# A change to a kernel

A Trainium2 kernel in Tile for eight cores. Each change is traced through the code before it is run; then its result is given, and at the end why.

## The inputs

From the reference program:

~~~python
D_MODEL = 1024
BATCH = 1
SEQ = 256
DEPTH = 1
GRID_W = 64
MEM_LEN = 256
MEM_HEADS = 4
MEM_HEAD_DIM = 128
HEAD_DIM = 64
NA_HEADS = 8
NA_WIN_ROWS = 8
NA_WIN_COLS = 16
DIL_GROUPS = ((128, 1), (512, 4), (2048, 16))
DIL_HEADS_PER_GROUP = 4
DIL_HEADS = DIL_HEADS_PER_GROUP * len(DIL_GROUPS)
DIL_BLOCK = 128
T5_BUCKETS = 32
T5_MAX_DIST = 1024
N_EXPERTS = 32
TOP_K = 4
D_FF = D_MODEL
SWIGLU_ALPHA = 1.702
SWIGLU_LIMIT = 7.0
MOE_BLOCK = 128
RMS_EPS = 1e-6
NEG_INF = -1e30
N_BRANCH = 3
WIDTH_A = NA_HEADS * HEAD_DIM
WIDTH_B = DIL_HEADS * HEAD_DIM
WIDTH_B_OUT = DIL_HEADS_PER_GROUP * HEAD_DIM
WIDTH_C = MEM_HEADS * MEM_HEAD_DIM
IN_COLS = 3 * WIDTH_A + 3 * WIDTH_B + WIDTH_C + N_BRANCH * D_MODEL
kernel_name = "hybrid_gated_na_dilated_mem_moe_encoder"
_drawn_inputs = setup_float32
def setup_float32(seed: int = 0) -> dict:
    key = jax.random.key(0)
    ks = jax.random.split(key, 24)
    f32 = jnp.float32
    nrm = lambda k, shape, s: jax.random.normal(k, shape, f32) * s
    L = DEPTH
    return {
        "x": nrm(ks[0], (BATCH, SEQ, D_MODEL), 1.0),
        "mem": nrm(ks[1], (BATCH, MEM_LEN, D_MODEL), 1.0),
        "attn_norm_g": 1.0 + nrm(ks[2], (L, D_MODEL), 0.02),
        "mem_norm_g": 1.0 + nrm(ks[3], (L, D_MODEL), 0.02),
        "w_in": nrm(ks[4], (L, D_MODEL, IN_COLS), D_MODEL ** -0.5),
        "w_mem_kv": nrm(ks[5], (L, D_MODEL, 2 * WIDTH_C), D_MODEL ** -0.5),
        "na_rpb": nrm(ks[6], (L, NA_HEADS, 2 * NA_WIN_ROWS - 1, 2 * NA_WIN_COLS - 1), 0.2),
        "t5_rel_bias": nrm(ks[7], (T5_BUCKETS, DIL_HEADS), 0.2),
        "w_branch_a": nrm(ks[8], (L, WIDTH_A, D_MODEL), WIDTH_A ** -0.5),
        "w_branch_b": nrm(ks[9], (L, WIDTH_B_OUT, D_MODEL), WIDTH_B_OUT ** -0.5),
        "w_branch_c": nrm(ks[10], (L, WIDTH_C, D_MODEL), WIDTH_C ** -0.5),
        "w_out": nrm(ks[11], (L, D_MODEL, D_MODEL), D_MODEL ** -0.5),
        "ffn_norm_g": 1.0 + nrm(ks[12], (L, D_MODEL), 0.02),
        "router_w": nrm(ks[13], (L, D_MODEL, N_EXPERTS), D_MODEL ** -0.5),
        "router_b": nrm(ks[14], (L, N_EXPERTS), 0.01),
        "expert_w_gate_up": nrm(ks[15], (L, N_EXPERTS, D_MODEL, 2 * D_FF), D_MODEL ** -0.5),
        "expert_b_gate_up": nrm(ks[16], (L, N_EXPERTS, 2 * D_FF), 0.02),
        "expert_w_down": nrm(ks[17], (L, N_EXPERTS, D_FF, D_MODEL), D_FF ** -0.5),
        "expert_b_down": nrm(ks[18], (L, N_EXPERTS, D_MODEL), 0.02),
        "final_norm_g": 1.0 + nrm(ks[19], (D_MODEL,), 0.02),
    }
def setup_float32(seed=0):
    import zlib
    import numpy as np
    out = dict(_drawn_inputs(seed))
    spreads = {}
    factors = {'mem_norm_g': 5.021,
     'expert_b_gate_up': 5.124,
     'expert_b_down': 5.932,
     'final_norm_g': 8.055,
     'na_rpb': 2.867,
     't5_rel_bias': 6.426,
     'router_b': 3.416}
    for name, (base, spread) in spreads.items():
        noise = np.random.default_rng([zlib.crc32(name.encode()), seed]).standard_normal(out[name].shape)
        drawn = base * np.exp(spread * noise) if base else spread * noise
        out[name] = __import__('jax').numpy.asarray(drawn.astype(out[name].dtype))
    for name, factor in factors.items():
        out[name] = (out[name] * factor).astype(out[name].dtype)
    return out
def setup_inputs():
    return {k: jnp.asarray(v).astype(jnp.bfloat16) for k, v in setup_float32(0).items()}
~~~

## The kernel

This version passes the check below. Parts that the changes do not touch are left out, as marked.

~~~python
import math
import numpy as np
import concourse.bass as bass
from concourse import mybir
from concourse.kernels.custom_comms.mesh import tile_mesh_einops_device
bf = mybir.dt.bfloat16
f32 = mybir.dt.float32
ACT = mybir.ActivationFunctionType
ALU = mybir.AluOpType
AX = mybir.AxisListType
ALL = [list(range(8))]
NEG = -1e30
EPS = 1e-6
CAP = 64
def input_shard_spec():
    a = ("core_a", "core_b", "hbm")
    return {
        "expert_w_gate_up": (None, a, None, None),
        "expert_w_down": (None, a, None, None),
        "expert_b_gate_up": (None, a, None),
        "expert_b_down": (None, a, None),
        "w_branch_a": (None, None, a),
        "w_branch_b": (None, None, a),
        "w_branch_c": (None, None, a),
        "w_out": (None, a, None),
    }
def _t5_tables():
    d = np.arange(-255, 257)
    n = np.abs(d)
    nf = np.maximum(n, 1).astype(np.float32)
    large = 8 + (np.log(nf / 8) / math.log(1024 / 8) * 8).astype(np.int32)
    large = np.minimum(large, 15)
    bucket = np.where(d > 0, 16, 0) + np.where(n < 8, n, large)
    onehot = (np.arange(32)[:, None] == bucket[None, :]).astype(np.float32)
    valid = np.stack([n <= 64, d % 4 == 0, d % 16 == 0])
    mask = np.where(valid, 0.0, NEG).astype(np.float32)
    return onehot, mask
def kernel(tc, ins, outs):
    nc = tc.nc
    import ml_dtypes
    V, S_, T, G, Y = nc.vector, nc.scalar, nc.tensor, nc.gpsimd, nc.sync
# ... lines 42 to 45 left out
    vd = nc.dram_tensor("t5_diag", [3, 512], bf)
# ... lines 47 to 52 left out
    DC, DR = mybir.DependencyClass, mybir.DependencyReason
    chain = []
    cost = []
    FLIGHT = 3.1
    def sdma(o, i, penalty=1.0):
        ins_ = Y.dma_start(out=o, in_=i)
        if chain:
            tc.add_manual_dep(ins_.ins, chain[-1].ins.name, info(DC.NoSync, DR.DATA), reason="order")
# ... lines 61 to 65 left out
        if n > 0:
            tc.add_manual_dep(ins_.ins, chain[n - 1].ins.name, info(DC.Sync, DR.DATA), reason="throttle")
        chain.append(ins_)
        cost.append(mine)
        return ins_
    def coll(o, i, stream=None, **kw):
        tile_mesh_einops_device(tc, o, i, replica_groups=ALL, stream=stream, **kw)
    AG = "R (b p) f -> S (R p) b f"
    A2A = "R (S p) b f -> S (b p) R f"
    from contextlib import ExitStack
    with ExitStack() as top:
        LL = top.enter_context(tc.sbuf_pool(name="ll", bufs=1))
        W0 = top.enter_context(tc.sbuf_pool(name="w0", bufs=1))
        mhalf = LL.tile([128, 2], f32, name="mhalf")
        V.memset(mhalf[:], -0.5)
        def rsq(o, i):
            n, m = o.shape
            V.tensor_scalar(o, i, 1.0 / 1024, EPS, op0=ALU.mult, op1=ALU.add)
            G.tensor_tensor(o, o, mhalf[0:n, 0:m], op=ALU.pow)
        ident = LL.tile([128, 128], bf, name="ident")
        tri = LL.tile([128, 128], bf, name="tri")
        ones = LL.tile([128, 128], bf, name="ones")
        iot = LL.tile([128, 1, CAP], f32, name="iot")
        V.memset(ones[:], 1.0)
        G.affine_select(out=ident[:], in_=ones[:], pattern=[[1, 128]], compare_op=ALU.is_equal, fill=0.0, base=0, channel_multiplier=-1)
        G.affine_select(out=tri[:], in_=ones[:], pattern=[[1, 128]], compare_op=ALU.is_gt, fill=0.0, base=0, channel_multiplier=-1)
        rev = LL.tile([128, 128], bf, name="rev")
        G.affine_select(out=rev[:], in_=ones[:], pattern=[[1, 128]], compare_op=ALU.is_equal, fill=0.0, base=-127, channel_multiplier=1)
        blk = LL.tile([128, 4, 32], f32, name="blk")
        blk0 = LL.tile([128, 32], f32, name="blk0")
# ... lines 96 to 98 left out
        xo = LL.tile([128, 256], bf, name="xo")
        gff = LL.tile([128, 256], bf, name="gff")
        gfi = LL.tile([128, 256], bf, name="gfi")
        x2 = LL.tile([128, 256], f32, name="x2")
        rw = LL.tile([128, 8, 32], bf, name="rw")
        rb = LL.tile([1, 32], bf, name="rb")
        brow = LL.tile([128, 128], bf, name="brow")
        bdn = LL.tile([4, 1024], bf, name="bdn")
        V.memset(brow[:], 0.0)
        hall = LL.tile([128, 8, 256], bf, name="hall")
        wall = LL.tile([128, 2, 32], bf, name="wall")
        wgu = [None] * 4
        wdn = [None] * 4
        for e in range(2):
            wgu[e] = W0.tile([128, 8, 2048], bf, name=f"wgu{e}")
            wdn[e] = W0.tile([128, 8, 1024], bf, name=f"wdn{e}")
        def expert_loads(e, gu=None, dn=None):
            gu = wgu[e] if gu is None else gu
            dn = wdn[e] if dn is None else dn
# ... lines 118 to 128 left out
            return todo
        def load_expert(e, between=()):
            between = list(between)
            for o, i in expert_loads(e):
                sdma(o, i)
                if between:
                    between.pop(0)()
            assert not between
        RR = top.enter_context(tc.sbuf_pool(name="rr", bufs=1))
        class _P1:
            off = 0
            def tile(self, shape, dt, name):
                n = int(np.prod(shape[1:])) * (4 if dt == f32 else 2)
                n = (n + 31) // 32 * 32
                t = RR.tile(shape, dt, name=name, offset=self.off)
                self.off += n
                assert self.off <= 49152
                return t
        P1 = _P1()
        with tc.sbuf_pool(name="p2", bufs=1) as P2, tc.psum_pool(name="ps", bufs=4) as PS:
            def psf(name="ps"):
                return PS.tile([128, 1024], f32, name=name, tag="ps")
            def psb(name="psb"):
                return PS.tile([128, 2048], bf, name=name, tag="ps")
            rx = P2.tile([128, 8, 256], bf, name="rx")
            wA = P2.tile([128, 4, 128], bf, name="wA")
            wB = P2.tile([128, 4, 128], bf, name="wB")
            wC = P2.tile([128, 4, 128], bf, name="wC")
            wo = P2.tile([128, 1024], bf, name="wo")
            tg = P2.tile([128, 3, 256], f32, name="tg")
            biasA = P2.tile([128, 2, 256], bf, name="biasA")
            biasB = P2.tile([128, 3, 256], bf, name="biasB")
            qc = P2.tile([128, 2, 128], bf, name="qc")
            mkT = P2.tile([128, 2, 256], bf, name="mkT")
            mv = P2.tile([128, 2, 128], bf, name="mv")
            qz = P2.tile([128, 5, 128], bf, name="qz")
            V.memset(qz[:], 0.0)
            V.memset(wB[:], 0.0)
            if True:
                xt = P1.tile([128, 2, 1024], bf, name="xt")
                mt = P1.tile([128, 2, 1024], bf, name="mt")
                asrc = RR.tile([128, 8, 256], bf, name="asrc", offset=0)
                mTl = RR.tile([128, 8, 256], bf, name="mTl", offset=4096)
                hT = P1.tile([128, 8, 256], bf, name="hT")
                hTl = P1.tile([128, 8, 256], bf, name="hTl")
                mT = P1.tile([128, 8, 256], bf, name="mT")
                rxb = P1.tile([128, 256], f32, name="rxb")
                rmb = P1.tile([128, 256], f32, name="rmb")
                cf = P1.tile([128, 256], f32, name="cf")
                idf = P1.tile([128, 128], f32, name="idf")
                onf = P1.tile([128, 128], f32, name="onf")
                dg = P1.tile([128, 128], f32, name="dg")
                wq = P1.tile([128, 8, 512], bf, name="wq")
                wqc = P1.tile([128, 8, 128], bf, name="wqc")
                wmk = P1.tile([128, 8, 128], bf, name="wmk")
                wmv = P1.tile([128, 8, 128], bf, name="wmv")
                wg = P1.tile([128, 8, 384], bf, name="wg")
                gx = P1.tile([128, 8], bf, name="gx")
                gm = P1.tile([128, 8], bf, name="gm")
                gxf = P1.tile([128, 8], f32, name="gxf")
                gmf = P1.tile([128, 8], f32, name="gmf")
                t5 = P1.tile([32, 12], bf, name="t5")
                t5s = P1.tile([32, 3], bf, name="t5s")
                oh = P1.tile([32, 512], bf, name="oh")
                mk3 = P1.tile([3, 512], bf, name="mk3")
                vsb = P1.tile([3, 512], bf, name="vsb")
# ... lines 195 to 204 left out
                rpb = ins["na_rpb"]
                def strip(h, rr):
                    off = (jp + 4 * h) * 465 + (6 + rr) * 31 - 48 - hf * 62
                    ap = bass.AP(rpb, off, [[1, 64], [31, 4], [1, 64]])
                    sdma(biasA[64 * rr:64 * rr + 64, h, :].rearrange("p (r c) -> p r c", c=64), ap)
# ... lines 210 to 230 left out
                small = [
# ... lines 232 to 241 left out
                    lambda: sdma(brow[0:64, :], ins["expert_b_gate_up"][0].rearrange("e (m f) -> (e m) f", f=128)),
                    lambda: sdma(bdn[:], ins["expert_b_down"][0]),
                ]
                load_expert(0, small)
                load_expert(1)
                for rr in range(2):
                    pr = slice(64 * rr, 64 * rr + 64)
                    for h in range(2):
                        b4 = biasA[pr, h, :].rearrange("p (r c) -> p r c", c=64)
                        G.affine_select(out=b4[:, :, 0:48], in_=b4[:, :, 0:48], pattern=[[0, 4], [1, 48]], compare_op=ALU.is_ge, fill=NEG, base=8 - 63, channel_multiplier=1)
                        G.affine_select(out=b4[:, :, 16:64], in_=b4[:, :, 16:64], pattern=[[0, 4], [-1, 48]], compare_op=ALU.is_gt, fill=NEG, base=8 - 16 + 63, channel_multiplier=-1)
                V.tensor_copy(idf[:], ident[:])
                V.tensor_copy(onf[:], ones[:])
                V.tensor_copy(gxf[:], gx[:])
                V.tensor_copy(gmf[:], gm[:])
                def stats_T(src, hi, lo, gf, rb_, nm):
                    ss = P1.tile([128, 2], f32, name=f"ss{nm}")
                    r = P1.tile([128, 2], f32, name=f"r{nm}")
                    sq = psf("sq")
                    pt = psb("pt" + nm)
                    for t in range(2):
                        S_.activation(sq[:], src[:, t, :], ACT.Square, accum_out=ss[:, t:t + 1])
                        for k in range(8):
                            T.transpose(pt[:, k * 256 + 128 * t:k * 256 + 128 * t + 128], src[:, t, :].rearrange("p (c k) -> p k c", k=8)[:, k, :], ident[:])
                    p8 = pt[:].rearrange("p (k f) -> p k f", k=8)
                    for k in range(0, 8, 2):
                        V.tensor_tensor(hi[:, k:k + 1, :], p8[:, k:k + 1, :], gf[:, k:k + 1].unsqueeze(2).to_broadcast([128, 1, 256]), op=ALU.mult)
                        S_.activation(hi[:, k + 1, :], p8[:, k + 1, :], ACT.Copy, scale=gf[:, k + 1:k + 2])
                    rsq(r[:], ss[:])
                    pr_ = psf("prb")
                    for t in range(2):
                        V.tensor_scalar(dg[:], idf[:], r[:, t:t + 1], None, op0=ALU.mult)
                        T.matmul(pr_[:, 128 * t:128 * t + 128], lhsT=onf[:], rhs=dg[:], start=True, stop=True)
                    V.tensor_copy(rb_[:], pr_[:, 0:256])
                    def low():
                        for k in range(8):
                            V.scalar_tensor_tensor(lo[:, k, :], p8[:, k, :], gf[:, k:k + 1], hi[:, k, :], op0=ALU.mult, op1=ALU.subtract)
                    return r, low
                rx_, lowx = stats_T(xt, hT, hTl, gxf, rxb, "x")
                wq5 = wq[:].rearrange("p k (c j d) -> p k j c d", c=2, j=4)
                for jj in range(2):
                    pq = psf("pq")
                    for j2 in range(2):
                        j = 2 * jj + j2
                        o = pq[:, 512 * j2:512 * j2 + 256]
                        for k in range(8):
                            for c in range(2):
                                T.matmul(o[64 * c:64 * c + 64], lhsT=wq5[:, k, j, c], rhs=hT[:, k, :], start=(k == 0), stop=(k == 7))
                        V.tensor_tensor(asrc[:, 2 * j, :], o, rxb[:], op=ALU.mult)
                        S_.activation(asrc[:, 2 * j + 1, :], asrc[:, 2 * j, :], ACT.Copy)
                coll(rx[:], asrc[:], stream="p", rearrange="R p S f -> S p R f")
                lowx()
                rm_, lowm = stats_T(mt, mT, mTl, gmf, rmb, "m")
                lowm()
                pc = psf("pc")
                for k in range(8):
                    T.matmul(pc[:, 0:256], lhsT=wqc[:, k, :], rhs=hT[:, k, :], start=(k == 0), stop=False)
                for k in range(8):
                    T.matmul(pc[:, 0:256], lhsT=wqc[:, k, :], rhs=hTl[:, k, :], start=False, stop=(k == 7))
                hsq = bass.ds(vhalf * 128, 128)
                V.scalar_tensor_tensor(cf[:, 0:128], pc[:, hsq], 128 ** -0.5, rxb[:, hsq], op0=ALU.mult, op1=ALU.mult)
                V.tensor_copy(qc[:, 0, ::-1], cf[:, 0:128])
                V.tensor_tensor(qc[:, 1, ::-1], cf[:, 0:128], qc[:, 0, ::-1], op=ALU.subtract)
                for k in range(8):
                    T.matmul(pc[:, 512:768], lhsT=wmk[:, k, :], rhs=mT[:, k, :], start=(k == 0), stop=False)
                for k in range(8):
                    T.matmul(pc[:, 512:768], lhsT=wmk[:, k, :], rhs=mTl[:, k, :], start=False, stop=(k == 7))
                V.tensor_tensor(cf[:], pc[:, 512:768], rmb[:], op=ALU.mult)
                V.tensor_copy(mkT[:, 0, :], cf[:])
                V.tensor_tensor(mkT[:, 1, :], cf[:], mkT[:, 0, :], op=ALU.subtract)
                pm = psf("pm")
                for t in range(2):
                    for k in range(8):
                        T.matmul(pm[:, 512 * t:512 * t + 128], lhsT=mT[:, k, 128 * t:128 * t + 128], rhs=wmv[:, k, :], start=(k == 0), stop=(k == 7))
                    V.tensor_scalar(mv[:, t, :], pm[:, 512 * t:512 * t + 128], rm_[:, t:t + 1], None, op0=ALU.mult)
                pg = psf("pg")
                for b in range(3):
                    for k in range(8):
                        T.matmul(pg[:, 256 * b:256 * b + 256], lhsT=wg[:, k, 128 * b:128 * b + 128], rhs=hT[:, k, :], start=(k == 0), stop=(k == 7))
                V.tensor_tensor(tg[:], pg[:, 0:768].rearrange("p (b f) -> p b f", b=3), rxb[:].unsqueeze(1).to_broadcast([128, 3, 256]), op=ALU.mult)
                S_.activation(tg[:].rearrange("p b f -> p (b f)"), tg[:].rearrange("p b f -> p (b f)"), ACT.Tanh, scale=0.5)
            wgu[2] = RR.tile([128, 8, 2048], bf, name="wgu2", offset=0)
            wdn[2] = RR.tile([128, 8, 1024], bf, name="wdn2", offset=32768)
            load_expert(2)
            dh = 0.125
            hs = bass.ds(vhalf * 128, 128)
            V.tensor_scalar(qz[0:64, 0, ::-1], rx[0:64, 0, hs], dh, None, op0=ALU.mult)
            V.tensor_scalar(qz[64:128, 1, ::-1], rx[64:128, 0, hs], dh, None, op0=ALU.mult)
            V.tensor_scalar(qz[64:128, 2, ::-1], rx[0:64, 3, hs], dh, None, op0=ALU.mult)
            V.tensor_scalar(qz[0:64, 3, ::-1], rx[64:128, 3, hs], dh, None, op0=ALU.mult)
            V.tensor_scalar(qz[64:128, 4, ::-1], rx[0:64, 4, hs], dh, None, op0=ALU.mult)
            s1 = psf("s1")
            s2 = psf("s2")
            for h in range(2):
                o = s1[:, 256 * h:256 * h + 256]
                T.matmul(o, lhsT=ident[:], rhs=biasA[:, h, :], start=True, stop=False)
                T.matmul(o, lhsT=qz[:, h, :], rhs=rx[:, 1, :], start=False, stop=True)
            for i, (a, b) in enumerate(((0, 0), (0, 1), (1, 0))):
                T.matmul(s1[:, 512:768], lhsT=qc[:, a, :], rhs=mkT[:, b, :], start=(i == 0), stop=(i == 2))
            for g in range(3):
# ... lines 342 to 344 left out
            nm = P2.tile([128, 4], f32, name="nm")
            z = P2.tile([128, 4], f32, name="z")
            rz = P2.tile([128, 4], f32, name="rz")
            p = P2.tile([128, 6, 256], bf, name="p", tag="A")
            pT = P2.tile([128, 12, 128], bf, name="pT", tag="B")
            vs = P2.tile([128, 3, 2, 128], bf, name="vs")
# ... lines 351 to 383 left out
            pay = P2.tile([128, 384], bf, name="pay")
            ag = P2.tile([128, 8, 384], bf, name="ag")
            V.memset(pay[64:128, 256:384], 0.0)
            V.tensor_copy(pay[:, 0:256], po[:, 0:256])
            S_.activation(pay[0:64, 256:384], po[0:64, 512:640], ACT.Copy)
            coll(ag[:], pay[:], stream="a", repeat="R p f -> S p R f")
            py = psf("py")
            for b, (wt, lo) in enumerate(((wA, 0), (wB, 256), (wC, 128))):
                for j in range(4):
                    T.matmul(py[:, 256 * b:256 * b + 256], lhsT=wt[:, j, :], rhs=ag[:, 2 * j:2 * j + 2, lo:lo + 128], start=(j == 0), stop=(j == 3))
            ym = P2.tile([128, 3, 256], f32, name="ym")
            mg = P2.tile([128, 256], bf, name="mg")
            V.scalar_tensor_tensor(ym[:].rearrange("p b f -> p (b f)"), tg[:].rearrange("p b f -> p (b f)"), 1.0, py[:, 0:768], op0=ALU.add, op1=ALU.mult)
            V.tensor_tensor(ym[:, 0, :], ym[:, 0, :], ym[:, 1, :], op=ALU.add)
            tp = "c (S a p) -> c S a p"
            V.tensor_tensor(mg[:].rearrange("c (a S p) -> c S a p", S=8, a=2), ym[:, 0, :].rearrange(tp, S=8, a=2), ym[:, 2, :].rearrange(tp, S=8, a=2), op=ALU.add)
            dsb = P2.tile([128, 4, 2, 256], bf, name="dsb", tag="B")
            for a in range(2):
                pd = psf("pd")
                for h in range(2):
                    T.matmul(pd[:, 512 * h:512 * h + 512], lhsT=mg[:, 128 * a:128 * a + 128], rhs=wo[:, 512 * h:512 * h + 512], start=True, stop=True)
# ... lines 405 to 409 left out
            dl = P2.tile([128, 8, 256], bf, name="dl")
            coll(dl[:], dsb[:].rearrange("p q a f -> p (q a) f"), stream="d", rearrange=A2A, sizes={"b": 8})
            ss = P2.tile([128, 1], f32, name="ss2")
            r2 = P2.tile([128, 1], f32, name="r2")
            hx = P2.tile([128, 256], f32, name="hx")
            hp = P2.tile([128, 256], bf, name="hp")
            lo_ = P2.tile([128, 256], bf, name="lo_")
            hTr = P2.tile([128, 16, 32], bf, name="hTr")
# ... lines 418 to 435 left out
            lg = P2.tile([32, 32], f32, name="lg")
            t8 = P2.tile([32, 8], f32, name="t8")
            nm2 = P2.tile([32, 1], f32, name="nm2")
            ex = P2.tile([32, 32], f32, name="ex")
            hw = P2.tile([32, 32], bf, name="hw")
            sm = P2.tile([32, 1], f32, name="sm")
# ... lines 442 to 449 left out
        M = top.enter_context(tc.sbuf_pool(name="moe", bufs=1, reuse_waits="tile"))
        MB = top.enter_context(tc.sbuf_pool(name="moe2", bufs=2, reuse_waits="tile"))
        PY = top.enter_context(tc.psum_pool(name="py", bufs=1))
        PG = top.enter_context(tc.psum_pool(name="pg", bufs=2))
        py = [PY.tile([128, 1024], f32, name=f"py{a}") for a in range(2)]
        wl = M.tile([128, 2, 4], f32, name="wl")
        mk = M.tile([128, 2, 4], bf, name="mk")
        wb = M.tile([128, 2, 4], bf, name="wb")
        wT = M.tile([4, 2, 128], bf, name="wT")
        posm = M.tile([128, 8], f32, name="posm")
        V.tensor_copy(wb[:], wall[:, :, bass.ds(vpid * 4, 4)])
        V.tensor_scalar(mk[:], wb[:], 0.0, None, op0=ALU.is_gt)
        V.tensor_copy(wl[:], wb[:])
        pp = PG.tile([128, 512], f32, name="ppos", tag="pg")
        T.matmul(pp[:, 0:4], lhsT=tri[:], rhs=mk[:, 0, :], start=True, stop=True)
        T.matmul(pp[:, 4:8], lhsT=tri[:], rhs=mk[:, 1, :], start=True, stop=False)
        T.matmul(pp[:, 4:8], lhsT=ones[:], rhs=mk[:, 0, :], start=False, stop=True)
        V.scalar_tensor_tensor(posm[:], mk[:].rearrange("p a e -> p (a e)"), -1000.0, pp[:, 0:8], op0=ALU.mult, op1=ALU.add)
        pw0 = PY.tile([128, 1024], bf, name="pw0", tag="dn")
        for a in range(2):
            T.transpose(pw0[0:4, 128 * a:128 * a + 128], wb[:, a, :], ident[:])
        V.tensor_copy(wT[:].rearrange("p a f -> p (a f)"), pw0[0:4, 0:256])
        for a in range(2):
            for h in range(2):
                T.matmul(py[a][:, 512 * h:512 * h + 512], lhsT=wT[:, a, :], rhs=bdn[:, 512 * h:512 * h + 512], start=True, stop=False)
        def dispatch(es, r, Sx, Sw, hg, swT):
            n = len(es)
            sel = slice(es[0], es[0] + n)
            pos = posm[:].rearrange("p (a e) -> p a e", a=2)[:, :, sel]
            wgt = wl[:, :, sel]
            for a in range(2):
                V.tensor_tensor(Sx[:, a], pos[:, a].unsqueeze(2).to_broadcast([128, n, CAP]), iot[:, r, :].unsqueeze(1).to_broadcast([128, n, CAP]), op=ALU.is_equal)
            nk = 512 // (CAP * n)
            for kk in range(0, 8, nk):
                ph = PG.tile([128, 512], f32, name="ph", tag="pg")
                for k in range(kk, kk + nk):
                    for a in range(2):
                        T.matmul(ph[:, CAP * n * (k - kk):CAP * n * (k - kk + 1)], lhsT=hall[:, 2 * (k // 2) + a, 128 * (k % 2):128 * (k % 2) + 128], rhs=Sx[:, a].rearrange("p e s -> p (e s)"), start=(a == 0), stop=(a == 1))
                hgo = hg[:, kk:kk + nk].rearrange("p k e s -> p (k e s)")
                if (kk // nk) % 2 == 0:
                    V.tensor_copy(hgo, ph[:])
                else:
                    S_.activation(hgo, ph[:], ACT.Copy)
            for a in range(2):
                V.tensor_tensor(Sw[:, a], Sx[:, a], wgt[:, a].unsqueeze(2).to_broadcast([128, n, CAP]), op=ALU.mult)
            pw = PY.tile([128, 1024], bf, name="pw", tag="tr")
            for e in range(n):
                for a in range(2):
                    T.transpose(pw[0:CAP, (2 * e + a) * 128:(2 * e + a) * 128 + 128], Sw[:, a, e, :], ident[:])
            V.tensor_copy(swT[:].rearrange("p e a t -> p (e a t)"), pw[0:CAP, 0:256 * n])
        def gate_up(e, W, x):
            aT = MB.tile([128, 8, CAP], bf, name="aT")
            for hh in range(2):
                pgu = PG.tile([128, 512], f32, name="pgu", tag="pg")
                for mm in range(4):
                    m = 4 * hh + mm
                    for g in range(2):
                        o = pgu[:, 256 * g + CAP * mm:256 * g + CAP * mm + CAP]
                        c = 16 * e + 8 * g + m
                        T.matmul(o, lhsT=brow[:], rhs=ident[:, c:c + 1].to_broadcast([128, CAP]), start=True, stop=False)
                        for k in range(8):
                            T.matmul(o, lhsT=W[:, k, 1024 * g + 128 * m:1024 * g + 128 * m + 128], rhs=x[:, k, :], start=False, stop=(k == 7))
                gc = MB.tile([128, 256], f32, name="gc")
                th = MB.tile([128, 256], f32, name="th")
                uc = MB.tile([128, 256], f32, name="uc")
                V.tensor_scalar(gc[:], pgu[:, 0:256], 7.0, None, op0=ALU.min)
                S_.activation(th[:], gc[:], ACT.Tanh, scale=0.851)
                V.tensor_scalar(uc[:], pgu[:, 256:512], 7.0, -7.0, op0=ALU.min, op1=ALU.max)
                V.scalar_tensor_tensor(th[:], th[:], 1.0, gc[:], op0=ALU.add, op1=ALU.mult)
                V.scalar_tensor_tensor(aT[:, 4 * hh:4 * hh + 4, :].rearrange("p m s -> p (m s)"), uc[:], 1.0, th[:], op0=ALU.add, op1=ALU.mult)
            return aT
        def combine(ysb, sw, last, hs=(0, 1)):
            for h in hs:
                for a in range(2):
                    T.matmul(py[a][:, 512 * h:512 * h + 512], lhsT=sw[:, a, :], rhs=ysb[:, 512 * h:512 * h + 512], start=False, stop=last)
        def expert(e, W, D, x, sw):
            aT = gate_up(e, W, x)
            pd = PY.tile([128, 512], f32, name="pd", tag="dn")
            for m in range(8):
                for k in range(8):
                    T.matmul(pd[:, CAP * m:CAP * m + CAP], lhsT=D[:, k, 128 * m:128 * m + 128], rhs=aT[:, k, :], start=(k == 0), stop=(k == 7))
            yT = MB.tile([128, 8, CAP], bf, name="yT")
            S_.activation(yT[:].rearrange("p m s -> p (m s)"), pd[:], ACT.Copy, scale=0.5)
            pt = PY.tile([128, 1024], bf, name="pt", tag="tr")
            for m in range(8):
                T.transpose(pt[0:CAP, 128 * m:128 * m + 128], yT[:, m, :], ident[:])
            ysb = MB.tile([CAP, 1024], bf, name="ysb")
            V.tensor_copy(ysb[:], pt[0:CAP, :])
            combine(ysb, sw, False)
        Sx = M.tile([128, 2, 4, CAP], bf, name="Sx")
        Sw = M.tile([128, 2, 4, CAP], bf, name="Sw")
        hg = M.tile([128, 8, 4, CAP], bf, name="hg")
        swT = M.tile([CAP, 4, 2, 128], bf, name="swT")
        dispatch([0, 1, 2, 3], 0, Sx, Sw, hg, swT)
        wgu[3] = wgu[0]
        wdn[3] = wdn[0]
        for e in range(3):
            expert(e, wgu[e], wdn[e], hg[:, :, e, :], swT[:, e])
            if e == 0:
                load_expert(3)
        aT = gate_up(3, wgu[3], hg[:, :, 3, :])
        ysb = M.tile([CAP, 1024], bf, name="ysb3")
        yx = M.tile([128, 8, 256], bf, name="yx")
        ysd = M.tile([128, 4, 2, 256], bf, name="ysd")
        for h in range(2):
            pd = PY.tile([128, 512], f32, name="pd3", tag=("dn", "tr")[h])
            for k in range(8):
                T.matmul(pd[0:CAP, :], lhsT=aT[:, k, :], rhs=wdn[3][:, k, 512 * h:512 * h + 512], start=(k == 0), stop=(k == 7))
            S_.activation(ysb[:, 512 * h:512 * h + 256], pd[0:CAP, 0:256], ACT.Copy, scale=0.5)
            V.tensor_scalar(ysb[:, 512 * h + 256:512 * h + 512], pd[0:CAP, 256:512], 0.5, None, op0=ALU.mult)
            combine(ysb, swT[:, 3], True, (h,))
            V.tensor_copy(ysd[:, 2 * h:2 * h + 2, 0, :], py[0][:, 512 * h:512 * h + 512].rearrange("p (q f) -> p q f", q=2))
            S_.activation(ysd[:, 2 * h:2 * h + 2, 1, :], py[1][:, 512 * h:512 * h + 512].rearrange("p (q f) -> p q f", q=2), ACT.Copy)
            coll(yx[64 * h:64 * h + 64, :, :], ysd[:, 2 * h:2 * h + 2, :, :].rearrange("p q a f -> p (q a) f"), stream=f"y{h}", rearrange=A2A, sizes={"b": 4})
        px = PG.tile([128, 512], f32, name="pxx", tag="pg")
        sf = M.tile([128, 1], f32, name="sf")
        rf = M.tile([128, 1], f32, name="rf")
        jk = M.tile([128, 256], f32, name="jk")
        of = M.tile([128, 256], bf, name="of")
        for h in range(2):
            hs = slice(64 * h, 64 * h + 64)
            for r in range(8):
                T.matmul(px[hs, 0:256], lhsT=ident[hs, hs], rhs=yx[hs, r, :], start=(r == 0), stop=(r == 7))
            V.tensor_tensor(x2[hs, :], x2[hs, :], px[hs, 0:256], op=ALU.add)
            S_.activation(jk[hs, :], x2[hs, :], ACT.Square, accum_out=sf[hs, :])
        pn = PG.tile([128, 512], f32, name="pn", tag="pg")
# ... lines 576 to 578 left out
        fo = M.tile([128, 8, 256], bf, name="fo")
# ... lines 580 to 583 left out
~~~

## The check

Each version is built for the chip and then run in the instruction-level simulator with its race detector on. The run must end, and the outputs must be finite and agree with the reference within bounds. A version can fail by a data race, a semaphore race, a deadlock, NaN or inf, wrong values, a read of memory that it has not written, or a refusal by the build. The simulator fills memory that was never written with NaN and refuses most reads of bytes that still belong to an earlier tile. Tile gives a tile its slot at its first write; tiles of one tag take their slots in the order in which the code first writes them, while other ready work may be reordered; a deadlock over slots is found when the kernel is built. The race detector takes semaphore waits and drains, with what follows from them, as order. Queue order serves between TensorE's matmuls and transposes, except in the row-tile case below; on another engine it does not order a compute instruction's write after an earlier compute instruction's read, whatever the distance. It also counts as data races, when nothing orders them, two engines on one PSUM bank and 32-partition quadrant, reads included; two matmuls from different row tiles of one tiling mode into one bank and quadrant; and two Pool instructions in which different Q7 cores both read or both write the same 16 partitions, the cores being counted from each operand's start partition. A wait on an engine's compute instruction covers its earlier compute instructions. Most reads of SBUF or PSUM bytes last written under another tensor's name are refused, padding included.

## Change 1, to the kernel above

~~~diff
--- before.py
+++ after.py
@@ -11,7 +11,7 @@
 ALL = [list(range(8))]
 NEG = -1e30
 EPS = 1e-6
-CAP = 64
+CAP = 56
 def input_shard_spec():
     a = ("core_a", "core_b", "hbm")
     return {
@@ -168,9 +168,9 @@
                 xt = P1.tile([128, 2, 1024], bf, name="xt")
                 mt = P1.tile([128, 2, 1024], bf, name="mt")
                 asrc = RR.tile([128, 8, 256], bf, name="asrc", offset=0)
-                mTl = RR.tile([128, 8, 256], bf, name="mTl", offset=4096)
+                whi = RR.tile([128, 2, 8, 128], bf, name="whi", offset=4096)
                 hT = P1.tile([128, 8, 256], bf, name="hT")
-                hTl = P1.tile([128, 8, 256], bf, name="hTl")
+                xT = P1.tile([128, 8, 256], bf, name="xT")
                 mT = P1.tile([128, 8, 256], bf, name="mT")
                 rxb = P1.tile([128, 256], f32, name="rxb")
                 rmb = P1.tile([128, 256], f32, name="rmb")
@@ -254,7 +254,7 @@
                 V.tensor_copy(onf[:], ones[:])
                 V.tensor_copy(gxf[:], gx[:])
                 V.tensor_copy(gmf[:], gm[:])
-                def stats_T(src, hi, lo, gf, rb_, nm):
+                def stats_T(src, raw, scaled, gf, rb_, nm):
                     ss = P1.tile([128, 2], f32, name=f"ss{nm}")
                     r = P1.tile([128, 2], f32, name=f"r{nm}")
                     sq = psf("sq")
@@ -264,20 +264,24 @@
                         for k in range(8):
                             T.transpose(pt[:, k * 256 + 128 * t:k * 256 + 128 * t + 128], src[:, t, :].rearrange("p (c k) -> p k c", k=8)[:, k, :], ident[:])
                     p8 = pt[:].rearrange("p (k f) -> p k f", k=8)
-                    for k in range(0, 8, 2):
-                        V.tensor_tensor(hi[:, k:k + 1, :], p8[:, k:k + 1, :], gf[:, k:k + 1].unsqueeze(2).to_broadcast([128, 1, 256]), op=ALU.mult)
-                        S_.activation(hi[:, k + 1, :], p8[:, k + 1, :], ACT.Copy, scale=gf[:, k + 1:k + 2])
+                    if scaled is not None:
+                        for k in range(0, 8, 2):
+                            V.tensor_tensor(scaled[:, k:k + 1, :], p8[:, k:k + 1, :], gf[:, k:k + 1].unsqueeze(2).to_broadcast([128, 1, 256]), op=ALU.mult)
+                            S_.activation(scaled[:, k + 1, :], p8[:, k + 1, :], ACT.Copy, scale=gf[:, k + 1:k + 2])
                     rsq(r[:], ss[:])
                     pr_ = psf("prb")
                     for t in range(2):
                         V.tensor_scalar(dg[:], idf[:], r[:, t:t + 1], None, op0=ALU.mult)
                         T.matmul(pr_[:, 128 * t:128 * t + 128], lhsT=onf[:], rhs=dg[:], start=True, stop=True)
                     V.tensor_copy(rb_[:], pr_[:, 0:256])
-                    def low():
-                        for k in range(8):
-                            V.scalar_tensor_tensor(lo[:, k, :], p8[:, k, :], gf[:, k:k + 1], hi[:, k, :], op0=ALU.mult, op1=ALU.subtract)
-                    return r, low
-                rx_, lowx = stats_T(xt, hT, hTl, gxf, rxb, "x")
+                    for h in range(2):
+                        S_.activation(raw[:, 4 * h:4 * h + 4, :], p8[:, 4 * h:4 * h + 4, :], ACT.Copy)
+                    return r
+                def split(E, w, hi, g, gf):
+                    E.tensor_tensor(hi, w[:], g[:].unsqueeze(2).to_broadcast([128, 8, 128]), op=ALU.mult)
+                    for k in range(8):
+                        E.scalar_tensor_tensor(w[:, k, :], w[:, k, :], gf[:, k:k + 1], hi[:, k, :], op0=ALU.mult, op1=ALU.subtract)
+                stats_T(xt, xT, hT, gxf, rxb, "x")
                 wq5 = wq[:].rearrange("p k (c j d) -> p k j c d", c=2, j=4)
                 for jj in range(2):
                     pq = psf("pq")
@@ -290,22 +294,21 @@
                         V.tensor_tensor(asrc[:, 2 * j, :], o, rxb[:], op=ALU.mult)
                         S_.activation(asrc[:, 2 * j + 1, :], asrc[:, 2 * j, :], ACT.Copy)
                 coll(rx[:], asrc[:], stream="p", rearrange="R p S f -> S p R f")
-                lowx()
-                rm_, lowm = stats_T(mt, mT, mTl, gmf, rmb, "m")
-                lowm()
+                split(G, wqc, whi[:, 0], gx, gxf)
+                rm_ = stats_T(mt, mT, None, gmf, rmb, "m")
+                split(V, wmk, whi[:, 1], gm, gmf)
+                V.tensor_tensor(wmv[:], wmv[:], gm[:].unsqueeze(2).to_broadcast([128, 8, 128]), op=ALU.mult)
                 pc = psf("pc")
-                for k in range(8):
-                    T.matmul(pc[:, 0:256], lhsT=wqc[:, k, :], rhs=hT[:, k, :], start=(k == 0), stop=False)
-                for k in range(8):
-                    T.matmul(pc[:, 0:256], lhsT=wqc[:, k, :], rhs=hTl[:, k, :], start=False, stop=(k == 7))
                 hsq = bass.ds(vhalf * 128, 128)
+                for i, w in enumerate((whi[:, 0], wqc)):
+                    for k in range(8):
+                        T.matmul(pc[:, 0:256], lhsT=w[:, k, :], rhs=xT[:, k, :], start=(i + k == 0), stop=(i + k == 8))
                 V.scalar_tensor_tensor(cf[:, 0:128], pc[:, hsq], 128 ** -0.5, rxb[:, hsq], op0=ALU.mult, op1=ALU.mult)
                 V.tensor_copy(qc[:, 0, ::-1], cf[:, 0:128])
                 V.tensor_tensor(qc[:, 1, ::-1], cf[:, 0:128], qc[:, 0, ::-1], op=ALU.subtract)
-                for k in range(8):
-                    T.matmul(pc[:, 512:768], lhsT=wmk[:, k, :], rhs=mT[:, k, :], start=(k == 0), stop=False)
-                for k in range(8):
-                    T.matmul(pc[:, 512:768], lhsT=wmk[:, k, :], rhs=mTl[:, k, :], start=False, stop=(k == 7))
+                for i, w in enumerate((whi[:, 1], wmk)):
+                    for k in range(8):
+                        T.matmul(pc[:, 512:768], lhsT=w[:, k, :], rhs=mT[:, k, :], start=(i + k == 0), stop=(i + k == 8))
                 V.tensor_tensor(cf[:], pc[:, 512:768], rmb[:], op=ALU.mult)
                 V.tensor_copy(mkT[:, 0, :], cf[:])
                 V.tensor_tensor(mkT[:, 1, :], cf[:], mkT[:, 0, :], op=ALU.subtract)
@@ -314,15 +317,6 @@
                     for k in range(8):
                         T.matmul(pm[:, 512 * t:512 * t + 128], lhsT=mT[:, k, 128 * t:128 * t + 128], rhs=wmv[:, k, :], start=(k == 0), stop=(k == 7))
                     V.tensor_scalar(mv[:, t, :], pm[:, 512 * t:512 * t + 128], rm_[:, t:t + 1], None, op0=ALU.mult)
-                pg = psf("pg")
-                for b in range(3):
-                    for k in range(8):
-                        T.matmul(pg[:, 256 * b:256 * b + 256], lhsT=wg[:, k, 128 * b:128 * b + 128], rhs=hT[:, k, :], start=(k == 0), stop=(k == 7))
-                V.tensor_tensor(tg[:], pg[:, 0:768].rearrange("p (b f) -> p b f", b=3), rxb[:].unsqueeze(1).to_broadcast([128, 3, 256]), op=ALU.mult)
-                S_.activation(tg[:].rearrange("p b f -> p (b f)"), tg[:].rearrange("p b f -> p (b f)"), ACT.Tanh, scale=0.5)
-            wgu[2] = RR.tile([128, 8, 2048], bf, name="wgu2", offset=0)
-            wdn[2] = RR.tile([128, 8, 1024], bf, name="wdn2", offset=32768)
-            load_expert(2)
             dh = 0.125
             hs = bass.ds(vhalf * 128, 128)
             V.tensor_scalar(qz[0:64, 0, ::-1], rx[0:64, 0, hs], dh, None, op0=ALU.mult)
@@ -387,6 +381,15 @@
             V.tensor_copy(pay[:, 0:256], po[:, 0:256])
             S_.activation(pay[0:64, 256:384], po[0:64, 512:640], ACT.Copy)
             coll(ag[:], pay[:], stream="a", repeat="R p f -> S p R f")
+            pg = psf("pg")
+            for b in range(3):
+                for k in range(8):
+                    T.matmul(pg[:, 256 * b:256 * b + 256], lhsT=wg[:, k, 128 * b:128 * b + 128], rhs=hT[:, k, :], start=(k == 0), stop=(k == 7))
+            V.tensor_tensor(tg[:], pg[:, 0:768].rearrange("p (b f) -> p b f", b=3), rxb[:].unsqueeze(1).to_broadcast([128, 3, 256]), op=ALU.mult)
+            S_.activation(tg[:].rearrange("p b f -> p (b f)"), tg[:].rearrange("p b f -> p (b f)"), ACT.Tanh, scale=0.5)
+            wgu[2] = RR.tile([128, 8, 2048], bf, name="wgu2", offset=0)
+            wdn[2] = RR.tile([128, 8, 1024], bf, name="wdn2", offset=32768)
+            load_expert(2)
             py = psf("py")
             for b, (wt, lo) in enumerate(((wA, 0), (wB, 256), (wC, 128))):
                 for j in range(4):
@@ -465,38 +468,34 @@
         T.matmul(pp[:, 4:8], lhsT=tri[:], rhs=mk[:, 1, :], start=True, stop=False)
         T.matmul(pp[:, 4:8], lhsT=ones[:], rhs=mk[:, 0, :], start=False, stop=True)
         V.scalar_tensor_tensor(posm[:], mk[:].rearrange("p a e -> p (a e)"), -1000.0, pp[:, 0:8], op0=ALU.mult, op1=ALU.add)
-        pw0 = PY.tile([128, 1024], bf, name="pw0", tag="dn")
-        for a in range(2):
-            T.transpose(pw0[0:4, 128 * a:128 * a + 128], wb[:, a, :], ident[:])
-        V.tensor_copy(wT[:].rearrange("p a f -> p (a f)"), pw0[0:4, 0:256])
-        for a in range(2):
-            for h in range(2):
-                T.matmul(py[a][:, 512 * h:512 * h + 512], lhsT=wT[:, a, :], rhs=bdn[:, 512 * h:512 * h + 512], start=True, stop=False)
-        def dispatch(es, r, Sx, Sw, hg, swT):
-            n = len(es)
-            sel = slice(es[0], es[0] + n)
-            pos = posm[:].rearrange("p (a e) -> p a e", a=2)[:, :, sel]
-            wgt = wl[:, :, sel]
+        def dispatch(e, r, E):
+            pos = posm[:].rearrange("p (a e) -> p a e", a=2)[:, :, e]
+            wgt = wl[:, :, e]
+            Sx = MB.tile([128, 2, CAP], bf, name="Sx")
+            Sw = MB.tile([128, 2, CAP], bf, name="Sw")
+            hg = MB.tile([128, 8, CAP], bf, name="hg")
+            sw = MB.tile([CAP, 2, 128], bf, name="sw")
+            V.tensor_tensor(Sx[:], pos.unsqueeze(2).to_broadcast([128, 2, CAP]), iot[:, r, :].unsqueeze(1).to_broadcast([128, 2, CAP]), op=ALU.is_equal)
+            ph = PY.tile([128, 512], f32, name="ph", tag="dn")
+            for k in range(8):
+                for a in range(2):
+                    T.matmul(ph[:, CAP * k:CAP * k + CAP], lhsT=hall[:, 2 * (k // 2) + a, 128 * (k % 2):128 * (k % 2) + 128], rhs=Sx[:, a, :], start=(a == 0), stop=(a == 1))
+            V.tensor_copy(hg[:, 0:4].rearrange("p k s -> p (k s)"), ph[:, 0:4 * CAP])
+            S_.activation(hg[:, 4:8].rearrange("p k s -> p (k s)"), ph[:, 4 * CAP:8 * CAP], ACT.Copy)
+            E.tensor_tensor(Sw[:], Sx[:], wgt.unsqueeze(2).to_broadcast([128, 2, CAP]), op=ALU.mult)
+            pw = PY.tile([128, 1024], bf, name="pw", tag="tr")
             for a in range(2):
-                V.tensor_tensor(Sx[:, a], pos[:, a].unsqueeze(2).to_broadcast([128, n, CAP]), iot[:, r, :].unsqueeze(1).to_broadcast([128, n, CAP]), op=ALU.is_equal)
-            nk = 512 // (CAP * n)
-            for kk in range(0, 8, nk):
-                ph = PG.tile([128, 512], f32, name="ph", tag="pg")
-                for k in range(kk, kk + nk):
-                    for a in range(2):
-                        T.matmul(ph[:, CAP * n * (k - kk):CAP * n * (k - kk + 1)], lhsT=hall[:, 2 * (k // 2) + a, 128 * (k % 2):128 * (k % 2) + 128], rhs=Sx[:, a].rearrange("p e s -> p (e s)"), start=(a == 0), stop=(a == 1))
-                hgo = hg[:, kk:kk + nk].rearrange("p k e s -> p (k e s)")
-                if (kk // nk) % 2 == 0:
-                    V.tensor_copy(hgo, ph[:])
-                else:
-                    S_.activation(hgo, ph[:], ACT.Copy)
+                T.transpose(pw[0:CAP, a * 128:a * 128 + 128], Sw[:, a, :], ident[:])
+            S_.activation(sw[:].rearrange("p a t -> p (a t)"), pw[0:CAP, 0:256], ACT.Copy)
+            return hg, sw
+        def weighted_bias():
+            pw0 = PY.tile([128, 1024], bf, name="pw0", tag="tr")
             for a in range(2):
-                V.tensor_tensor(Sw[:, a], Sx[:, a], wgt[:, a].unsqueeze(2).to_broadcast([128, n, CAP]), op=ALU.mult)
-            pw = PY.tile([128, 1024], bf, name="pw", tag="tr")
-            for e in range(n):
-                for a in range(2):
-                    T.transpose(pw[0:CAP, (2 * e + a) * 128:(2 * e + a) * 128 + 128], Sw[:, a, e, :], ident[:])
-            V.tensor_copy(swT[:].rearrange("p e a t -> p (e a t)"), pw[0:CAP, 0:256 * n])
+                T.transpose(pw0[0:4, 128 * a:128 * a + 128], wb[:, a, :], ident[:])
+            V.tensor_copy(wT[:].rearrange("p a f -> p (a f)"), pw0[0:4, 0:256])
+            for a in range(2):
+                for h in range(2):
+                    T.matmul(py[a][:, 512 * h:512 * h + 512], lhsT=wT[:, a, :], rhs=bdn[:, 512 * h:512 * h + 512], start=True, stop=False)
         def gate_up(e, W, x):
             aT = MB.tile([128, 8, CAP], bf, name="aT")
             for hh in range(2):
@@ -509,12 +508,12 @@
                         T.matmul(o, lhsT=brow[:], rhs=ident[:, c:c + 1].to_broadcast([128, CAP]), start=True, stop=False)
                         for k in range(8):
                             T.matmul(o, lhsT=W[:, k, 1024 * g + 128 * m:1024 * g + 128 * m + 128], rhs=x[:, k, :], start=False, stop=(k == 7))
-                gc = MB.tile([128, 256], f32, name="gc")
-                th = MB.tile([128, 256], f32, name="th")
-                uc = MB.tile([128, 256], f32, name="uc")
-                V.tensor_scalar(gc[:], pgu[:, 0:256], 7.0, None, op0=ALU.min)
+                gc = MB.tile([128, 4 * CAP], f32, name="gc")
+                th = MB.tile([128, 4 * CAP], f32, name="th")
+                uc = MB.tile([128, 4 * CAP], f32, name="uc")
+                V.tensor_scalar(gc[:], pgu[:, 0:4 * CAP], 7.0, None, op0=ALU.min)
                 S_.activation(th[:], gc[:], ACT.Tanh, scale=0.851)
-                V.tensor_scalar(uc[:], pgu[:, 256:512], 7.0, -7.0, op0=ALU.min, op1=ALU.max)
+                V.tensor_scalar(uc[:], pgu[:, 256:256 + 4 * CAP], 7.0, -7.0, op0=ALU.min, op1=ALU.max)
                 V.scalar_tensor_tensor(th[:], th[:], 1.0, gc[:], op0=ALU.add, op1=ALU.mult)
                 V.scalar_tensor_tensor(aT[:, 4 * hh:4 * hh + 4, :].rearrange("p m s -> p (m s)"), uc[:], 1.0, th[:], op0=ALU.add, op1=ALU.mult)
             return aT
@@ -529,25 +528,26 @@
                 for k in range(8):
                     T.matmul(pd[:, CAP * m:CAP * m + CAP], lhsT=D[:, k, 128 * m:128 * m + 128], rhs=aT[:, k, :], start=(k == 0), stop=(k == 7))
             yT = MB.tile([128, 8, CAP], bf, name="yT")
-            S_.activation(yT[:].rearrange("p m s -> p (m s)"), pd[:], ACT.Copy, scale=0.5)
+            S_.activation(yT[:].rearrange("p m s -> p (m s)"), pd[:, 0:8 * CAP], ACT.Copy, scale=0.5)
             pt = PY.tile([128, 1024], bf, name="pt", tag="tr")
             for m in range(8):
                 T.transpose(pt[0:CAP, 128 * m:128 * m + 128], yT[:, m, :], ident[:])
             ysb = MB.tile([CAP, 1024], bf, name="ysb")
             V.tensor_copy(ysb[:], pt[0:CAP, :])
             combine(ysb, sw, False)
-        Sx = M.tile([128, 2, 4, CAP], bf, name="Sx")
-        Sw = M.tile([128, 2, 4, CAP], bf, name="Sw")
-        hg = M.tile([128, 8, 4, CAP], bf, name="hg")
-        swT = M.tile([CAP, 4, 2, 128], bf, name="swT")
-        dispatch([0, 1, 2, 3], 0, Sx, Sw, hg, swT)
         wgu[3] = wgu[0]
         wdn[3] = wdn[0]
+        nxt = dispatch(0, 0, G)
         for e in range(3):
-            expert(e, wgu[e], wdn[e], hg[:, :, e, :], swT[:, e])
+            hg, sw = nxt
+            if e == 0:
+                weighted_bias()
+            nxt = dispatch(e + 1, 0, G)
+            expert(e, wgu[e], wdn[e], hg, sw)
             if e == 0:
                 load_expert(3)
-        aT = gate_up(3, wgu[3], hg[:, :, 3, :])
+        hg, sw = nxt
+        aT = gate_up(3, wgu[3], hg)
         ysb = M.tile([CAP, 1024], bf, name="ysb3")
         yx = M.tile([128, 8, 256], bf, name="yx")
         ysd = M.tile([128, 4, 2, 256], bf, name="ysd")
@@ -557,7 +557,7 @@
                 T.matmul(pd[0:CAP, :], lhsT=aT[:, k, :], rhs=wdn[3][:, k, 512 * h:512 * h + 512], start=(k == 0), stop=(k == 7))
             S_.activation(ysb[:, 512 * h:512 * h + 256], pd[0:CAP, 0:256], ACT.Copy, scale=0.5)
             V.tensor_scalar(ysb[:, 512 * h + 256:512 * h + 512], pd[0:CAP, 256:512], 0.5, None, op0=ALU.mult)
-            combine(ysb, swT[:, 3], True, (h,))
+            combine(ysb, sw, True, (h,))
             V.tensor_copy(ysd[:, 2 * h:2 * h + 2, 0, :], py[0][:, 512 * h:512 * h + 512].rearrange("p (q f) -> p q f", q=2))
             S_.activation(ysd[:, 2 * h:2 * h + 2, 1, :], py[1][:, 512 * h:512 * h + 512].rearrange("p (q f) -> p q f", q=2), ACT.Copy)
             coll(yx[64 * h:64 * h + 64, :, :], ysd[:, 2 * h:2 * h + 2, :, :].rearrange("p q a f -> p (q a) f"), stream=f"y{h}", rearrange=A2A, sizes={"b": 4})
~~~

### Trace

1. The diff, in order.
- `CAP` goes from 64 to 56, which alters `iot`, `aT`, `yT`, `ysb` and every slot column.
- `mTl` at offset 4096 becomes `whi` [128,2,8,128]; `hTl` becomes `xT`.
- `stats_T` writes a raw transpose and optionally a scaled one; `low()` goes.
- `split` builds hi and lo weights: `wqc` on GpSimd, `wmk` on VectorE. `wmv` is scaled in place.
- The `pc` groups use hi and lo weights against `xT` and `mT`.
- The `pg` gate block and `load_expert(2)` move behind `coll(ag[:], ...)`.
- `dispatch` works per expert with `MB` tiles; `ph` uses tag "dn", `pw` and `pw0` tag "tr"; `weighted_bias` runs inside the loop.
- `gate_up` and `expert` slice to `4 * CAP` and `8 * CAP`; the loop hands `nxt` on.

2. Bytes of the replaced tiles. `mTl` took 8*256*2 = 4096 bytes and `whi` takes 2*8*128*2 = 4096. `hTl` and `xT` are both 4096, so every later `P1` offset is unchanged and the 49152 assertion still holds.

3. What lies under `whi`? `xt` is 0..4095 and `mt` is 4096..8191, so `whi` covers exactly `mt`. Formerly `lowm()` wrote `mTl` after all reads of `mt`. Now `split(G, wqc, whi[:, 0], gx, gxf)` stands before `stats_T(mt, ...)`, which reads `mt` by Square and by 16 transposes. Does the write destroy `mt`? A slot is given at the first write, and a release depends on all accessors of the old tile. `whi` therefore waits for the Squares and transposes of `mt`, later in the text though they are.

4. Does that wait close a cycle? The readers of `mt` need `sq`, `ptm` and `ssm`. `sq` and `ptm` follow `pq`, `pq` in tag "ps" with four slots; the earlier tiles `sq`, `ptx`, `prb`, `pq` are released by work on x alone, and none needs `whi`. `ssm` has its own offset. The Squares are on ScalarE and the transposes on TensorE, while the blocked write is on GpSimd. The only GpSimd work in `stats_T` is the `pow`, which no reader of `mt` needs. `pc`, the first consumer of `whi`, comes after `prb` in tag order. No cycle follows if `mt` is held first.

5. Could `whi` take the bytes before `mt` is loaded? Then `pc` behind `ptm` would make a cycle. The write needs `wqc` and `gx`, whose loads, like that of `mt`, are in left-out lines. All those loads precede in the code, and those of `wqc` and `mt` run in one `sdma` chain, but the order inside it cannot be read. The printed lines show no such inversion; a residual risk stays here.

6. Legality of `split`. `E.tensor_tensor` and `E.scalar_tensor_tensor` on GpSimd touch only SBUF: `wqc`, `whi`, `gx`, `gxf`. The Trainium skill says GpSimd has no PSUM access, and none is asked. All operands start at partition 0, so each Q7 core keeps its own 16 partitions. The write of `w[:, k, :]` over bytes that the product read is ordered, because that instruction also reads `hi`, the product's output. Whether the builder takes `scalar_tensor_tensor` on this engine is not shown by a printed line.

7. Values. `hi` is bf16(w*g), and lo is w*g minus hi, with `gxf` a copy of `gx`. hi + lo against exact raw x replaces w against hi + lo of x*g, so precision is alike. `start=(i + k == 0)` is true only at (0,0), and `stop=(i + k == 8)` only at (1,7). `pc[:, 0:256]` and `pc[:, 512:768]` lie in separate 2 KiB banks. `mv` rounds w*g once, where x*g was rounded before. `hT` still holds scaled x for `pq` and `pg`.

8. `raw` copies: `p8[:, 4h:4h+4, :]` is [128,4,256] on both sides, and the two halves cover k = 0..7. The bf16 reads of PSUM are allowed on ScalarE; Tile serializes VectorE and ScalarE within one bank.

9. The moved gate block. `tg` is written before its reader `ym`, which still follows. `pg` enters "ps" after `po` and before `py`; `po` is freed by the `pay` copies, so `pg` does not depend on a later tile. `wgu[2]` at 0..32767 and `wdn[2]` at 32768..49151 cover `wg`, `hT` and `rxb`; their loads now wait for `pg`'s reads. `expert_loads` and `sdma` are partly left out, but `load_expert(2)` still follows `load_expert(1)` in the chain. `load_expert(3)` still follows it.

10. PSUM in the MoE: `py0`, `py1` take four banks, "dn" one, "tr" one, "pg" two, which is eight. Order in "dn": `ph0`, `ph1`, `pd0`, `ph2`, `pd1`, `ph3`, `pd2`, `pd3`. In "tr": `pw`(0), `pw0`, `pw`(1), `pt`(0), `pw`(2), `pt`(1), `pw`(3), `pt`(2), `pd3`. Each occupant is drained by a copy that needs no later occupant. `pd0` needs `aT`, from `hg` 0, which `ph0` has already given.

11. `MB` with two slots. First trip: `hg`, `sw` of 0 and 1 are live. Middle trip e = 1: `dispatch(2)` reuses slot 0 after `expert(0)` has read `hg` 0 and combined `sw` 0, both earlier in the code. Last trip e = 2: `dispatch(3)` reuses slot 1 after `expert(1)`. After the loop, `nxt` is expert 3. That closes the rotation.

12. Shapes at 56. `ph` takes 8*56 = 448 of 512 columns, cut 0:224 and 224:448. `pgu` takes 0:224 and 256:480, and the slices read only those. `pd[:, 0:8 * CAP]` reads 448 written columns; the unsliced read that would meet unwritten columns is gone. Transposes write partitions 0..55 and the copies read `0:CAP`. `sw[:, a, :]` is [56,128] against `ysb` [56,512], contraction 56 on both. Per-column groups in one bank run one after another, so a `start` clearing bits harms no open sum.

13. `py` seeding: `weighted_bias()` issues `start=True` once per bank before `expert(0)` calls `combine(..., False)`. Both write the same bytes, so the order is kept. `wT` is written from `pw0[0:4, 0:256]` before use.

14. Is 56 enough? 256 tokens times 4 over 32 experts gives a mean of 32; with a binomial spread near 5.3, 56 lies about 4.5 spreads above. Correlated tokens could widen the spread, but `iot` would need more than 56 hits on one expert. The exact count cannot be formed on paper.

15. Weighing: no certain fault was met. The riskiest new access is the write of `whi[:, 0]` over `mt` ahead of its readers in the text, closed by the slot wait on `mt`'s release and by readers that need nothing from `whi`. Residual risks are a slot deadlock there, the GpSimd instruction, and an expert with more than 56 tokens. The forecast is a pass.

Verdict before the run: it passes the check (chance of passing: 66 in 100).

### Result

The version was refused by the build.

~~~text
ValueError: I-424: Engine Pool is invalid for TensorScalarPtr instruction. Must be DVE. A scalar_tensor_tensor runs only on the Vector engine (DVE), and the compiler refuses the program. Use nc.vector.scalar_tensor_tensor
~~~

## Trying a fix

The message refuses a TensorScalarPtr instruction on engine Pool and names `scalar_tensor_tensor`, which only the Vector engine takes. Step 6 left exactly this open. In `split` the engine is the parameter `E`, and `split(G, wqc, whi[:, 0], gx, gxf)` binds it to GpSimd, so the loop over `k` issues eight such instructions there. `split(V, wmk, ...)` is legal. The other printed use of an engine parameter, in `dispatch`, is a `tensor_tensor` only. The repair here issues the eight subtractions on VectorE. Changing the call to `V` would also move the product, which GpSimd may keep; naming `V` on the one refused line in `split` is narrower and serves both calls.

~~~diff
--- before.py
+++ after.py
@@ -281,5 +281,5 @@
                     E.tensor_tensor(hi, w[:], g[:].unsqueeze(2).to_broadcast([128, 8, 128]), op=ALU.mult)
                     for k in range(8):
-                        E.scalar_tensor_tensor(w[:, k, :], w[:, k, :], gf[:, k:k + 1], hi[:, k, :], op0=ALU.mult, op1=ALU.subtract)
+                        V.scalar_tensor_tensor(w[:, k, :], w[:, k, :], gf[:, k:k + 1], hi[:, k, :], op0=ALU.mult, op1=ALU.subtract)
                 stats_T(xt, xT, hT, gxf, rxb, "x")
                 wq5 = wq[:].rearrange("p k (c j d) -> p k j c d", c=2, j=4)
~~~

No Pool `scalar_tensor_tensor` remains, and the arithmetic and byte totals are unchanged. VectorE now waits for the GpSimd product, which Tile orders through `hi` and `w`. That product waits for the last use of `mt`, whose Squares and transposes need nothing from the VectorE subtractions, so no new cycle is seen. The refusal may have hidden a slot deadlock at `whi` or an expert with more than 56 tokens; both remain moderate risks. Chance of passing: 77 in 100.

The patched version passed the check.

The run confirms that the Pool instruction was the fault and that nothing it hid fails the check; the patched version was not run on a chip. The patch cures the fault for the check. It gives up forming the low part of `wqc` on GpSimd, where only the product stays, so VectorE takes eight more instructions. The code shows no other printed `scalar_tensor_tensor` on Pool.

## Why change 1 failed

The deciding rule comes from the build's message: on the Pool engine this instruction is refused, whatever its operands, bytes and waits. Before the change, every printed `scalar_tensor_tensor` was written on `V` by name, the one in `low()` included, so none could land on another engine. Passing the engine as a parameter took that away.

On a chip. The build refuses this version, so no program exists and nothing reaches a chip.

The trace in hindsight. Step 15 went wrong in its weighing. Step 6 had tested memory and partitions, then written "Whether the builder takes `scalar_tensor_tensor` on this engine is not shown by a printed line." Step 15 carried that as a residual risk under a forecast of a pass, and named the write of `whi` over `mt` as the riskiest access instead.

The printed code gave a hint, not a proof: every printed `scalar_tensor_tensor` before the change is issued by `V`, while the compute instructions printed on `G` are `affine_select` and `tensor_tensor`. The change was thus the first printed use of this instruction on Pool.

Step 4 calls `pc` the first consumer of `whi`, but the loop in `split` reads it earlier as `hi[:, k, :]`, as step 6 itself says; the refusal does not turn on this. Step 5 leaves open that `whi` takes the bytes before `mt` is loaded. Tile keeps the first writes of overlapping tiles placed by offset in program order, so with the load of `mt` earlier in the code, as step 5 takes it to be, that inversion cannot occur. The patched version keeps the tiles and the 56 slots of steps 5 and 14, and it passed, so it has no slot deadlock over `whi`, and no overflow put its outputs out of bounds. The pass does not give the token count of any expert.

To carry over. When a change hands an engine to a helper as a parameter, check each instruction inside for each engine passed: a `scalar_tensor_tensor` must be issued on the Vector engine, even where `tensor_tensor` is accepted on GpSimd.
